# Row stage rewritten as a fully unrolled, software-pipelined schedule, with an even split of the projection columns over PSUM banks and separate semaphores for the hidden-state stores

A Trainium2 kernel in raw Bass, reviewed for correctness before it was run.

## The reference

~~~python
import math, functools
import jax, jax.numpy as jnp
from jax import lax
import numpy as np
D_MODEL = 1024
BATCH = 1
SEQ = 2048
DEPTH = 1
DEC_BATCH = 1
DEC_SEQ = 64
PAST_LEN = 1024
CHUNK = 64
D_CONV = 1024
CONV_W = 31
N_HEADS = 16
N_KV_HEADS = 4
HEAD_DIM = 64
GROUP = N_HEADS // N_KV_HEADS
D_ATTN = N_HEADS * HEAD_DIM
IDX_HEADS = 8
IDX_DIM = 64
TOPK_MAX = 256
N_BUCKETS = 32
MAX_DIST = 128
Q_BLOCK = 128
EPS = 1e-6
SPLITS = (2 * D_CONV, D_CONV, D_ATTN, N_KV_HEADS * HEAD_DIM, N_KV_HEADS * HEAD_DIM, D_ATTN,
          IDX_HEADS * IDX_DIM, IDX_DIM, IDX_HEADS, 2 * D_MODEL)
D_IN = 2 * D_CONV + D_CONV + 2 * D_ATTN + 2 * N_KV_HEADS * HEAD_DIM + IDX_HEADS * IDX_DIM + IDX_DIM + IDX_HEADS + 2 * D_MODEL
kernel_name = 'hybrid_conformer_dsa_stream_step'
def rmsnorm(x, g):
    xf = x.astype(jnp.float32)
    y = xf * lax.rsqrt(jnp.mean(xf * xf, axis=-1, keepdims=True) + EPS)
    return (y * g.astype(jnp.float32)).astype(x.dtype)
def layernorm(x, g, b):
    xf = x.astype(jnp.float32)
    mu = jnp.mean(xf, axis=-1, keepdims=True)
    var = jnp.mean(jnp.square(xf - mu), axis=-1, keepdims=True)
    y = (xf - mu) * lax.rsqrt(var + EPS) * g.astype(jnp.float32) + b.astype(jnp.float32)
    return y.astype(x.dtype)
def split_in(z):
    offs, acc = [], 0
    for s in SPLITS[:-1]:
        acc += s
        offs.append(acc)
    return jnp.split(z, offs, axis=-1)
def t5_bucket(rel):
    nb = N_BUCKETS // 2
    ret = jnp.where(rel > 0, nb, 0)
    n = jnp.abs(rel)
    max_exact = nb // 2
    nf = jnp.maximum(n, 1).astype(jnp.float32)
    large = max_exact + (jnp.log(nf / max_exact) / math.log(MAX_DIST / max_exact) * (nb - max_exact)).astype(jnp.int32)
    large = jnp.minimum(large, nb - 1)
    return ret + jnp.where(n < max_exact, n, large)
def gather_rows(t, idx):
    return jax.vmap(lambda tb, ib: tb[ib])(t, idx)
def attend_block(q, qi, wi, qpos, k_all, v_all, ki_all, kpos, rel_bias, top_k):
    f32 = jnp.float32
    B, Q = q.shape[0], q.shape[1]
    s = jnp.einsum('bqhd,bsd->bqhs', qi.astype(f32), ki_all.astype(f32)) * (IDX_DIM ** -0.5)
    score = jnp.einsum('bqhs,bqh->bqs', jax.nn.relu(s), wi.astype(f32))
    qc = qpos // CHUNK
    admissible = (kpos[None, :] // CHUNK) <= qc[:, None]
    score = jnp.where(admissible[None], score, -jnp.inf)
    _, idx = lax.top_k(score, top_k)
    sel_pos = kpos[idx]
    valid = (sel_pos // CHUNK) <= qc[None, :, None]
    k_sel = gather_rows(k_all, idx).astype(f32)
    v_sel = gather_rows(v_all, idx).astype(f32)
    qg = q.reshape(B, Q, N_KV_HEADS, GROUP, HEAD_DIM).astype(f32)
    logits = jnp.einsum('bqhgd,bqkhd->bqhgk', qg, k_sel) * (HEAD_DIM ** -0.5)
    bias = rel_bias.astype(f32)[t5_bucket(sel_pos - qpos[None, :, None])]
    bias = bias.reshape(B, Q, top_k, N_KV_HEADS, GROUP).transpose(0, 1, 3, 4, 2)
    logits = jnp.where(valid[:, :, None, None, :], logits + bias, -jnp.inf)
    p = jax.nn.softmax(logits, axis=-1)
    o = jnp.einsum('bqhgk,bqkhd->bqhgd', p, v_sel)
    return o.reshape(B, Q, D_ATTN).astype(q.dtype)
def sparse_attention(q, k, v, qi, ki, wi, past, rel_bias):
    B, Lq = q.shape[0], q.shape[1]
    if past is None:
        P = 0
        k_all, v_all, ki_all = k, v, ki
    else:
        k_past, v_past, ki_past = past
        P = k_past.shape[1]
        k_all = jnp.concatenate([k_past.astype(k.dtype), k], axis=1)
        v_all = jnp.concatenate([v_past.astype(v.dtype), v], axis=1)
        ki_all = jnp.concatenate([ki_past.astype(ki.dtype), ki], axis=1)
    Lk = P + Lq
    top_k = min(TOPK_MAX, Lk // 4)
    qpos = P + jnp.arange(Lq, dtype=jnp.int32)
    kpos = jnp.arange(Lk, dtype=jnp.int32)
    attend = functools.partial(attend_block, k_all=k_all, v_all=v_all, ki_all=ki_all,
                               kpos=kpos, rel_bias=rel_bias, top_k=top_k)
    if Lq > Q_BLOCK:
        nb = Lq // Q_BLOCK
        def to_blocks(t):
            return jnp.moveaxis(t.reshape((B, nb, Q_BLOCK) + t.shape[2:]), 1, 0)
        out = lax.map(lambda a: attend(a[0], a[1], a[2], a[3]),
                      (to_blocks(q), to_blocks(qi), to_blocks(wi), qpos.reshape(nb, Q_BLOCK)))
        return jnp.moveaxis(out, 0, 1).reshape(B, Lq, D_ATTN)
    return attend(q, qi, wi, qpos)
def conv_branch(a, conv_prev, conv_w, conv_b, ln_g, ln_b):
    u = a[..., :D_CONV] * jax.nn.sigmoid(a[..., D_CONV:])
    up = jnp.concatenate([conv_prev.astype(u.dtype), u], axis=1)
    y = lax.conv_general_dilated(up, conv_w[:, None, :].astype(u.dtype), window_strides=(1,),
                                 padding='VALID', dimension_numbers=('NWC', 'WIO', 'NWC'),
                                 feature_group_count=D_CONV) + conv_b
    y = jax.nn.silu(layernorm(y, ln_g, ln_b))
    return y, up[:, -(CONV_W - 1):]
def sublayer(x, c, conv_prev, past, rel_bias, ada_w, ada_b, g_pre, g_post, w_in,
             conv_w, conv_b, ln_g, ln_b, w_conv_out, w_attn_out, w_out):
    B, L = x.shape[0], x.shape[1]
    shift, scale, gate = jnp.split(jax.nn.silu(c) @ ada_w + ada_b, 3, axis=-1)
    h = rmsnorm(x, g_pre) * (1 + scale[:, None]) + shift[:, None]
    z = h @ w_in
    a_conv, g_conv, q, k, v, g_attn, qi, ki, wi, gm = split_in(z)
    y_c, conv_new = conv_branch(a_conv, conv_prev, conv_w, conv_b, ln_g, ln_b)
    y_c = (y_c * jax.nn.silu(g_conv)) @ w_conv_out
    q = q.reshape(B, L, N_HEADS, HEAD_DIM)
    k = k.reshape(B, L, N_KV_HEADS, HEAD_DIM)
    v = v.reshape(B, L, N_KV_HEADS, HEAD_DIM)
    qi = qi.reshape(B, L, IDX_HEADS, IDX_DIM)
    wi = wi * (IDX_HEADS ** -0.5)
    o = sparse_attention(q, k, v, qi, ki, wi, past, rel_bias)
    y_a = (o * jax.nn.silu(g_attn)) @ w_attn_out
    gm_c, gm_a = jnp.split(jax.nn.sigmoid(gm), 2, axis=-1)
    y = (gm_c * y_c + gm_a * y_a) @ w_out
    y = rmsnorm(y, g_post)
    return x + gate[:, None] * y, conv_new, k, v, ki
def setup_inputs(seed: int = 0) -> dict:
    key = jax.random.key(seed)
    ks = jax.random.split(key, 22)
    def n(k, shape, s):
        return jax.random.normal(k, shape, jnp.float32) * s
    return {
        'x_prompt': n(ks[0], (BATCH, SEQ, D_MODEL), 1.0),
        'x_sample': n(ks[1], (DEC_BATCH, DEC_SEQ, D_MODEL), 1.0),
        'c_prompt': n(ks[2], (BATCH, D_MODEL), 1.0),
        'c_sample': n(ks[3], (DEC_BATCH, D_MODEL), 1.0),
        'cache_k': n(ks[4], (DEPTH, DEC_BATCH, PAST_LEN, N_KV_HEADS, HEAD_DIM), 1.0),
        'cache_v': n(ks[5], (DEPTH, DEC_BATCH, PAST_LEN, N_KV_HEADS, HEAD_DIM), 1.0),
        'cache_kidx': n(ks[6], (DEPTH, DEC_BATCH, PAST_LEN, IDX_DIM), 1.0),
        'state_conv': n(ks[7], (DEPTH, DEC_BATCH, CONV_W - 1, D_CONV), 0.5),
        'rel_bias': n(ks[8], (N_BUCKETS, N_HEADS), 0.5),
        'ada_w': n(ks[9], (DEPTH, D_MODEL, 3 * D_MODEL), D_MODEL ** -0.5),
        'ada_b': n(ks[10], (DEPTH, 3 * D_MODEL), 0.02),
        'norm_pre': 1.0 + n(ks[11], (DEPTH, D_MODEL), 0.05),
        'norm_post': 1.0 + n(ks[12], (DEPTH, D_MODEL), 0.05),
        'w_in': n(ks[13], (DEPTH, D_MODEL, D_IN), D_MODEL ** -0.5),
        'conv_w': n(ks[14], (DEPTH, CONV_W, D_CONV), CONV_W ** -0.5),
        'conv_b': n(ks[15], (DEPTH, D_CONV), 0.02),
        'conv_ln_g': 1.0 + n(ks[16], (DEPTH, D_CONV), 0.05),
        'conv_ln_b': n(ks[17], (DEPTH, D_CONV), 0.02),
        'w_conv_out': n(ks[18], (DEPTH, D_CONV, D_MODEL), D_CONV ** -0.5),
        'w_attn_out': n(ks[19], (DEPTH, D_ATTN, D_MODEL), D_ATTN ** -0.5),
        'w_out': n(ks[20], (DEPTH, D_MODEL, D_MODEL), D_MODEL ** -0.5),
    }
def reference(x_prompt, x_sample, c_prompt, c_sample, cache_k, cache_v, cache_kidx, state_conv,
              rel_bias, ada_w, ada_b, norm_pre, norm_post, w_in, conv_w, conv_b, conv_ln_g,
              conv_ln_b, w_conv_out, w_attn_out, w_out):
    xp, xs = x_prompt, x_sample
    kp_l, vp_l, kip_l, cp_l = [], [], [], []
    ks_l, vs_l, kis_l, cs_l = [], [], [], []
    for l in range(DEPTH):
        params = (rel_bias, ada_w[l], ada_b[l], norm_pre[l], norm_post[l], w_in[l], conv_w[l],
                  conv_b[l], conv_ln_g[l], conv_ln_b[l], w_conv_out[l], w_attn_out[l], w_out[l])
        zeros_conv = jnp.zeros((xp.shape[0], CONV_W - 1, D_CONV), xp.dtype)
        xp, cp, kp, vp, kip = sublayer(xp, c_prompt, zeros_conv, None, *params)
        xs, cs, kss, vss, kis = sublayer(xs, c_sample, state_conv[l],
                                         (cache_k[l], cache_v[l], cache_kidx[l]), *params)
        kp_l.append(kp); vp_l.append(vp); kip_l.append(kip); cp_l.append(cp)
        ks_l.append(kss); vs_l.append(vss); kis_l.append(kis); cs_l.append(cs)
    return (xp, xs,
            jnp.stack(kp_l), jnp.stack(vp_l), jnp.stack(kip_l), jnp.stack(cp_l),
            jnp.stack(ks_l), jnp.stack(vs_l), jnp.stack(kis_l), jnp.stack(cs_l))
_drawn_inputs = setup_inputs
def setup_inputs(seed=0):
    import zlib
    import numpy as np
    out = dict(_drawn_inputs(seed))
    spreads = {}
    factors = {'conv_b': 3.937, 'conv_ln_b': 5.993}
    for name, (base, spread) in spreads.items():
        noise = np.random.default_rng([zlib.crc32(name.encode()), seed]).standard_normal(out[name].shape)
        drawn = base * np.exp(spread * noise) if base else spread * noise
        out[name] = __import__('jax').numpy.asarray(drawn.astype(out[name].dtype))
    for name, factor in factors.items():
        out[name] = (out[name] * factor).astype(out[name].dtype)
    return out
~~~

## The kernel before

This version passed the check below.

Parts that the change does not touch are left out, as marked.

~~~python
import math
from contextlib import ExitStack
import numpy as np
import concourse.bass as bass
from concourse import mybir
F32 = mybir.dt.float32
F32R = mybir.dt.float32r
BF16 = mybir.dt.bfloat16
F16 = mybir.dt.float16
I32 = mybir.dt.int32
ALU = mybir.AluOpType
ACT = mybir.ActivationFunctionType
AX = mybir.AxisListType
ds = bass.ds
P = 128
D = 1024
KC = D // P
SEQ, DEC, PAST = 2048, 64, 1024
T = SEQ + DEC
NT = SEQ // P
CHUNK = 64
CONV_W = 31
STATE = CONV_W - 1
HEADS, KV, HD = 16, 4, 64
GROUP = HEADS // KV
IH = 8
TOPK = 256
NB = 32
EPS = 1e-6
KEYS = SEQ + PAST + DEC
SKEYS = PAST + DEC
C_A, C_AG, C_GC, C_Q = 0, D, 2 * D, 3 * D
C_K = 4 * D
C_V = C_K + KV * HD
C_GA = C_V + KV * HD
C_QI = C_GA + D
C_KI = C_QI + IH * HD
C_WI = C_KI + HD
C_GM = C_WI + IH
ROWW = 2 * KV * HD + HD + IH
UPAD = STATE + SEQ + STATE + DEC
YW = UPAD - STATE
NEAR = 2 * P
BROW = NEAR + P - 1
NEG = -1e30
LOWEST = -3.0e38
HALVES = ((0, SEQ // 2), (SEQ // 2, SEQ // 2 + DEC))
R_CONV, R_GPRE, R_GPOST, R_LNG, R_LNB, R_CONVB, R_ADAB, R_C, R_STATE = 0, 31, 32, 33, 34, 35, 36, 39, 41
NROWS = R_STATE + STATE
# ... lines 50 to 68 left out
class Memory:
    def __init__(self, nc, ctx):
        self.nc, self.ctx = nc, ctx
        sb = lambda n, s, d=F32: ctx.enter_context(nc.sbuf_tensor(n, s, d))
# ... lines 73 to 82 left out
        self.psum = [ctx.enter_context(nc.psum_tensor(f"psum{i}", [P, 2048], F32)) for i in range(2)]
# ... lines 84 to 86 left out
        ctx.enter_context(nc.sbuf_tensor("arena", [P, size // 4 - 16], F32))
        self.end = self.base + size - 64
    def bank(self, n):
        return self.psum[n // 4][:, (n % 4) * 512:(n % 4 + 1) * 512]
    def layout(self, name, parts):
# ... lines 92 to 98 left out
def setup_stage(nc, mem, x, w, scr):
    with ExitStack() as ctx:
        sem = lambda n: ctx.enter_context(nc.semaphore("setup_" + n))
# ... lines 102 to 107 left out
        NA = 6
# ... lines 109 to 135 left out
        def _(act):
            for g in range(4):
                act.dma_start(xall[:, 4 * g:4 * g + 4, :],
                              x["x_prompt"][0, 512 * g:512 * g + 512, :].rearrange("(i p) d -> p i d", p=P)).then_inc(s_x, 16)
            act.dma_start(xall[0:DEC, NT, :], x["x_sample"][0]).then_inc(s_x, 16)
            act.dma_start(kc[:], x["cache_k"][0, 0].rearrange("(i p) g d -> p i (g d)", p=P)).then_inc(s_cache, 16)
            act.dma_start(kic[:], x["cache_kidx"][0, 0].rearrange("(i p) d -> p i d", p=P)).then_inc(s_cache, 16)
# ... lines 143 to 149 left out
            for i in range(NT + 1):
                if i:
                    act.wait_ge(s_ss, i)
                nc.scalar.activation(squares, xall[:, i, :], ACT.Square, accum_out=ss[:, i:i + 1]).then_inc(s_ss, 1)
            act.wait_ge(s_ms, 1)
            nc.scalar.activation(mem.rstd[:], ss[:], ACT.Sqrt).then_inc(s_sqrt, 1)
            act.wait_ge(s_cte, 6)
            act.dma_start(scr["k"][0:P, SEQ:SEQ + PAST], kct[:, 0, :]).then_inc(s_store, 16)
            act.dma_start(scr["k"][P:2 * P, SEQ:SEQ + PAST], kct[:, 1, :]).then_inc(s_store, 16)
            act.dma_start(scr["ki"][:, SEQ:SEQ + PAST], kict[:]).then_inc(s_store, 16)
            for h in range(HEADS):
                act.wait_ge(s_be, h + 1)
# ... lines 162 to 166 left out
        def _(pool):
            nc.gpsimd.memset(mem.ident[:], 0.0).then_inc(s_ident, 1)
            pool.wait_ge(s_ident, 1)
            nc.gpsimd.affine_select(out=mem.ident[:], in_=mem.ident[:], compare_op=ALU.not_equal, fill=1.0, base=0,
                                    pattern=[[-1, P]], channel_multiplier=1).then_inc(s_ident, 1)
            nc.gpsimd.memset(mem.ones[:], 1.0)
            nc.gpsimd.memset(mem.mean_ones[:], 1.0 / D).then_inc(s_ident, 1)
            w_in = w["w_in"][0].rearrange("(c p) n -> p c n", p=P)
            for j in range(4):
# ... lines 176 to 179 left out
                for col, at, n in cuts:
                    s, e = max(lo, at), min(lo + W4, at + n)
                    if s < e:
                        pool.dma_start(wraw[:, :, s - lo:e - lo], w_in[:, :, col + s - at:col + e - at]).then_inc(s_wraw, 16)
                pool.wait_ge(s_wraw, 16 * (j + 1 if j < 3 else 5))
                nc.gpsimd.tensor_copy(whi[:, :, lo:lo + W4], wraw[:]).then_inc(s_hi, 1)
                pool.wait_ge(s_hi, j + 1)
                nc.gpsimd.tensor_tensor(wlo[:, :, lo:lo + W4], wraw[:], whi[:, :, lo:lo + W4].bitcast(F32),
                                        ALU.subtract).then_inc(s_split, 1)
        @block.vector
        def _(dve):
            nc.vector.memset(xall[DEC:P, NT, :], 0.0).then_inc(s_zero, 1)
            for j in range(2):
                dve.wait_ge(s_vt, j + 1)
                nc.vector.tensor_copy(mem.vecs[:, 4 * j:4 * j + 4, :],
                                      mem.bank(j)[:, 0:4 * NROWS].rearrange("p (c r) -> p c r", c=4)).then_inc(s_vecs, 1)
            nc.vector.tensor_tensor(mem.fold[:], mem.ident[:, 0:HD], mem.ident[:, HD:P], ALU.add).then_inc(s_dve, 1)
            for j in range(6):
                dve.wait_ge(s_ct, j + 1)
# ... lines 199 to 204 left out
            dve.wait_ge(s_sqrt, 1)
            nc.vector.reciprocal(mem.rstd[:], mem.rstd[:]).then_inc(s_dve, 1)
            dve.wait_ge(s_dve, 2)
            nc.vector.tensor_tensor(newton[:], mem.rstd[:], mem.rstd[:], ALU.mult).then_inc(s_dve, 1)
            dve.wait_ge(s_dve, 3)
            nc.vector.tensor_tensor(newton[:], newton[:], ss[:], ALU.mult).then_inc(s_dve, 1)
            dve.wait_ge(s_dve, 4)
            nc.vector.tensor_scalar(newton[:], newton[:], -0.5, 1.5, ALU.mult, ALU.add).then_inc(s_dve, 1)
            dve.wait_ge(s_dve, 5)
            nc.vector.tensor_tensor(mem.rstd[:], mem.rstd[:], newton[:], ALU.mult).then_inc(s_dve, 1)
            dve.wait_ge(s_mm, NA)
            for j in range(3):
# ... lines 217 to 223 left out
            for h in range(HEADS):
                dve.wait_ge(s_b, h + 1)
                if h >= 2:
                    dve.wait_ge(s_bst[h % 2], 16 * (h // 2))
                nc.vector.tensor_copy(brow[:, h % 2, :], mem.bank(5 if h % 2 else 4)[:, 0:BROW]).then_inc(s_be, 1)
            dve.wait_ge(s_dve, 8)
        @block.tensor
# ... lines 231 to 234 left out
                for c in range(4):
                    last = nc.tensor.transpose(mem.bank(j)[:, c * NROWS:(c + 1) * NROWS], rows[:, (4 * j + c) * P:(4 * j + c + 1) * P],
                                               mem.ident[0:NROWS, 0:NROWS])
                last.then_inc(s_vt, 1)
            pe.wait_ge(s_cache, 32)
            for j in range(6):
                if j >= 2:
                    pe.wait_ge(s_cte, j - 1)
                for i in range(4):
                    tile = 4 * (j // 3) + i
                    src = kc[:, tile, (j % 3) * P:(j % 3 + 1) * P] if j % 3 < 2 else kic[:, tile, :]
                    rows_out = P if j % 3 < 2 else HD
                    last = nc.tensor.transpose(mem.bank(2 + j % 2)[0:rows_out, i * P:(i + 1) * P], src, mem.ident[:])
                last.then_inc(s_ct, 1)
            pe.wait_ge(s_silu, 1)
            for j in range(NA):
                pe.wait_ge(s_ada[j % 2], 16 * (j // 2 + 1))
                for f in range(4):
                    col = 2 * (4 * j + f)
                    for c in range(KC):
                        last = nc.tensor.matmul(mem.bank(0)[:, col:col + 2], ada[j % 2][:, c, f * P:(f + 1) * P], silu_c[:, c, :],
                                                start=(c == 0), stop=(c == KC - 1))
                last.then_inc(s_mm, 1)
            pe.wait_ge(s_bias, 32)
            for h in range(HEADS):
                if h >= 2:
                    pe.wait_ge(s_be, h - 1)
                nc.tensor.matmul(mem.bank(5 if h % 2 else 4)[:, 0:BROW], relb[:, h:h + 1].to_broadcast([NB, P]), onehot[:],
                                 start=True, stop=True).then_inc(s_b, 1)
    return xall, whi, wlo
def is_later(before):
    return not isinstance(before, int) or before > 0
def wait_later(engine, sem, count):
    if is_later(count):
        engine.wait_ge(sem, count)
def row_stage(nc, mem, x, out, scr, xall, whi, wlo):
    with ExitStack() as ctx:
        sem = lambda n: ctx.enter_context(nc.semaphore("row_" + n))
        parts = mem.layout("rw", [([P, NT + 1, D], F32), ([P, KC, ROWW], F32R), ([P, KC, ROWW], F32R)]
                           + [([P, D], F32)] * 2 + [([P, KC, P], F32)] * 2 + [([P, KC, P], F32R)] * 4
                           + [([P, ROWW], F32)] * 2 + [([P, 3, P], F32)] * 2)
        xn, h, hhi, hlo, stage, kt = parts[3:5], parts[5:7], parts[7:9], parts[9:11], parts[11:13], parts[13:15]
        s_xn, s_t, s_h, s_hi, s_lo, s_mm, s_stage, s_kt, s_kte = (sem(n) for n in
            ("xn", "t", "h", "hi", "lo", "mm", "stage", "kt", "kte"))
        s_out = [sem("out0"), sem("out1")]
        NOUT = 7
        KVW = 2 * KV * HD
        tr = mem.psum[0][:, 0:D]
        kv = [mem.bank(2), mem.bank(3)]
        kw = [mem.bank(4), mem.bank(5)]
        ktp = mem.bank(6)
        block = ctx.enter_context(nc.Block())
        def tiles(engine, body):
            for b in range(2):
                body(b, b, 0)
            with engine.Fori(1, NT // 2) as i:
                for b in range(2):
                    body(2 * i + b, b, i)
            body(NT, 0, NT // 2)
        @block.scalar
        def _(act):
            nc.scalar.preload_act_table(ACT.Copy)
            def norm(t, b, before):
                if is_later(before):
                    act.wait_ge(s_t, t - 1)
                nc.scalar.activation(xn[b][:], xall[:, ds(t, 1), :], ACT.Copy, scale=mem.rstd[:, ds(t, 1)]).then_inc(s_xn, 1)
            def high(t, b, before):
                act.wait_ge(s_h, t + 1)
                if is_later(before):
                    act.wait_ge(s_mm, t - 1)
                    act.wait_ge(s_out[b], 16 * NOUT * before)
                nc.scalar.copy(hhi[b][:], h[b][:]).then_inc(s_hi, 1)
            norm(0, 0, 0)
            for b in range(2):
                norm(b + 1, 1 - b, b)
                high(b, b, 0)
            with act.Fori(1, NT // 2) as i:
                for b in range(2):
                    norm(2 * i + b + 1, 1 - b, i)
                    high(2 * i + b, b, i)
            high(NT, 0, NT // 2)
        @block.vector
        def _(dve):
            def tile(t, b, before):
                stream = 0 if not (isinstance(t, int) and t == NT) else 1
                dve.wait_ge(s_t, t + 1)
                if is_later(before):
                    dve.wait_ge(s_lo, t - 1)
                for c in range(KC):
                    last = nc.vector.tensor_scalar(h[b][:, c, :], tr[:, c * P:(c + 1) * P], mem.mod_a[:, c, stream:stream + 1],
                                                   mem.mod[:, 0, c, stream:stream + 1], ALU.mult, ALU.add)
                last.then_inc(s_h, 1)
                dve.wait_ge(s_mm, t + 1)
                if is_later(before):
                    dve.wait_ge(s_out[b], 16 * NOUT * before)
                    dve.wait_ge(s_kt, t - 1)
                nc.vector.tensor_copy(stage[b][:, 0:KVW], kv[b]).then_inc(s_stage, 1)
                nc.vector.tensor_copy(stage[b][:, KVW:ROWW], kw[b][:, 0:HD + IH]).then_inc(s_stage, 1)
                nc.vector.tensor_scalar(mem.wi[:, ds(t, 1), :], kw[b][:, HD:HD + IH], IH ** -0.5, None, ALU.mult).then_inc(s_stage, 1)
                dve.wait_ge(s_kt, t + 1)
                nc.vector.tensor_copy(kt[b][:, 0:2, :], ktp[:, 0:2 * P].rearrange("p (c q) -> p c q", c=2)).then_inc(s_kte, 1)
                nc.vector.tensor_copy(kt[b][0:HD, 2, :], ktp[0:HD, 2 * P:3 * P]).then_inc(s_kte, 1)
            tiles(dve, tile)
        @block.gpsimd
        def _(pool):
            def low(t, b, before):
                pool.wait_ge(s_hi, t + 1)
                nc.gpsimd.tensor_tensor(hlo[b][:], h[b][:], hhi[b][:].bitcast(F32), ALU.subtract).then_inc(s_lo, 1)
            tiles(pool, low)
        @block.tensor
        def _(pe):
            def turn(t, b):
                pe.wait_ge(s_xn, t + 1)
                if not (isinstance(t, int) and t == 0):
                    pe.wait_ge(s_h, t)
                for c in range(KC):
                    last = nc.tensor.transpose(tr[:, c * P:(c + 1) * P], xn[b][:, c * P:(c + 1) * P], mem.ident[:])
                last.then_inc(s_t, 1)
            def product(t, b, before):
                pe.wait_ge(s_lo, t + 1)
                if is_later(before):
                    pe.wait_ge(s_stage, 3 * (t - 1))
                for c in range(KC):
                    for lhs, rhs in ((hhi[b], whi), (hhi[b], wlo), (hlo[b], whi)):
                        start, stop = c == 0 and rhs is whi and lhs is hhi[b], c == KC - 1 and lhs is hlo[b]
                        nc.tensor.matmul(kv[b], lhs[:, c, :], rhs[:, c, 0:KVW], start=start, stop=stop)
                        last = nc.tensor.matmul(kw[b][:, 0:HD + IH], lhs[:, c, :], rhs[:, c, KVW:ROWW], start=start, stop=stop)
                last.then_inc(s_mm, 1)
                pe.wait_ge(s_stage, 3 * (t + 1))
                if not (isinstance(t, int) and t == 0):
                    pe.wait_ge(s_kte, 2 * t)
                for c in range(2):
                    nc.tensor.transpose(ktp[:, c * P:(c + 1) * P], stage[b][:, c * P:(c + 1) * P], mem.ident[:])
                nc.tensor.transpose(ktp[0:HD, 2 * P:3 * P], stage[b][:, KVW:KVW + HD], mem.ident[:]).then_inc(s_kt, 1)
            turn(0, 0)
            for b in range(2):
                turn(b + 1, 1 - b)
                product(b, b, 0)
            with pe.Fori(1, NT // 2) as i:
                for b in range(2):
                    turn(2 * i + b + 1, 1 - b)
                    product(2 * i + b, b, i)
            product(NT, 0, NT // 2)
        @block.sync
        def _(sp):
            def store(t, b, before):
                sample = isinstance(t, int) and t == NT
                n = DEC if sample else P
                r = t * P if not sample else SEQ
                rows = ds(t * P, P) if not sample else slice(0, DEC)
                tok = ds(r, n)
                ktok = ds(t * P, P) if not sample else slice(SEQ + PAST, KEYS)
                k_out, v_out, ki_out = ((out["k_sample"], out["v_sample"], out["ki_sample"]) if sample
                                        else (out["k_prompt"], out["v_prompt"], out["ki_prompt"]))
                sp.wait_ge(s_lo, t + 1)
                sp.dma_start(scr["hhi"][:, :, tok], hhi[b][:, :, 0:n].bitcast(F32)).then_inc(s_out[b], 16)
                sp.dma_start(scr["hlo"][:, :, tok], hlo[b][:, :, 0:n].bitcast(F32)).then_inc(s_out[b], 16)
                sp.wait_ge(s_stage, 3 * (t + 1))
                sp.dma_start(k_out[rows, :], stage[b][0:n, 0:KV * HD]).then_inc(s_out[b], 16)
                sp.dma_start(v_out[rows, :], stage[b][0:n, KV * HD:2 * KV * HD]).then_inc(s_out[b], 16)
                sp.dma_start(ki_out[rows, :], stage[b][0:n, KVW:KVW + HD]).then_inc(s_out[b], 16)
                sp.wait_ge(s_kte, 2 * (t + 1))
                sp.dma_start(scr["k"].rearrange("(c p) t -> p c t", p=P)[:, :, ktok], kt[b][:, 0:2, 0:n]).then_inc(s_out[b], 16)
                sp.dma_start(scr["ki"][:, ktok], kt[b][0:HD, 2, 0:n]).then_inc(s_out[b], 16)
            tiles(sp, store)
            sp.wait_ge(s_out[0], 16 * NOUT * (NT // 2 + 1))
            sp.wait_ge(s_out[1], 16 * NOUT * (NT // 2))
class Sections:
    def __init__(self, sections):
        self.sections, self.first = sections, [0]
        for _, steps in sections:
            self.first.append(self.first[-1] + steps)
    def run(self, engine, body, ahead=None, behind=None):
        for k, (section, steps) in enumerate(self.sections):
            if ahead:
                ahead(section, k)
            body(section, 0, self.first[k])
            with engine.Fori(1, steps) as i:
                body(section, i, self.first[k] + i)
            if behind:
                behind(section, k)
class Products:
    def __init__(self, nc, sem, raw, whi, wlo, psum, ones):
        self.ones = ones[:].unsqueeze(2).to_broadcast([P, KC, P])
        self.nc, self.raw, self.whi, self.wlo, self.psum = nc, raw, whi, wlo, psum
        self.s_raw = [sem("raw0"), sem("raw1")]
        self.s_hi, self.s_split, self.s_mm, self.s_read = sem("hi"), sem("split"), sem("mm"), sem("read")
    def load(self, engine, b, before, src):
        if is_later(before):
            engine.wait_ge(self.s_split, 2 * before + b - 1)
        engine.dma_start(self.raw[b][:], src).then_inc(self.s_raw[b], 16)
    def split(self, pool, b, before):
        pool.wait_ge(self.s_raw[b], 16 * before + 16)
        if is_later(before):
            pool.wait_ge(self.s_mm, 2 * before + b - 1)
        self.nc.gpsimd.tensor_tensor(self.whi[b][:], self.raw[b][:], self.ones, ALU.mult).then_inc(self.s_hi, 1)
        pool.wait_ge(self.s_hi, 2 * before + b + 1)
        self.nc.gpsimd.tensor_tensor(self.wlo[b][:], self.raw[b][:], self.whi[b][:].bitcast(F32),
                                     ALU.subtract).then_inc(self.s_split, 1)
    def product(self, pe, b, before, ahi, alo, width):
        pe.wait_ge(self.s_split, 2 * before + b + 1)
        if is_later(before):
            pe.wait_ge(self.s_read, 2 * before + b - 1)
        for c in range(KC):
            for k, (w, a) in enumerate(((self.whi, ahi), (self.whi, alo), (self.wlo, ahi))):
                for at, n in widths(0, width):
                    last = self.nc.tensor.matmul(self.psum[b][:, at:at + n], w[b][:, c, :], a[:, c, at:at + n],
                                                 start=(c == 0 and k == 0), stop=(c == KC - 1 and k == 2))
        last.then_inc(self.s_mm, 1)
def score_stage(nc, mem, w, scr):
    W = HALVES[1][1]
    offs = score_offset(NT)
    with ExitStack() as ctx:
        sem = lambda n: ctx.enter_context(nc.semaphore("qi_" + n))
# ... lines 449 to 478 left out
        def _(act):
            nc.scalar.preload_act_table(ACT.Copy)
            for n in range(8):
                b, (t0, width) = n % 2, HALVES[n // 4]
                act.wait_ge(pr.s_mm, n + 1)
                if n >= 2:
                    act.wait_ge(s_store[b], 16 * (n // 2))
                nc.scalar.copy(stage[b][:, 0:width], psum[b][:, 0:width]).then_inc(pr.s_read, 1)
                act.wait_ge(pr.s_read, n + 1)
                act.dma_start(scr["qi"][(n % 4) * P:(n % 4 + 1) * P, t0:t0 + width], stage[b][:, 0:width]).then_inc(s_store[b], 16)
            for b in range(2):
                act.wait_ge(s_store[b], 16 * 4)
    with ExitStack() as ctx:
        sem = lambda n: ctx.enter_context(nc.semaphore("sc_" + n))
# ... lines 493 to 501 left out
        def _(sp):
            for half in range(2):
                sp.dma_start(ki_raw[half * HD:(half + 1) * HD, :], scr["ki"]).then_inc(s_ki, 16)
            for n, t in enumerate(tiles):
                b = n % 2
                q = P if t < NT else DEC
                if n >= 2:
                    sp.wait_ge(s_lo, n - 1)
                if t == NT:
                    sp.wait_ge(s_pad, 1)
# ... lines 512 to 515 left out
        def _(pool):
            for n, t in enumerate(tiles):
                b = n % 2
                if t == NT:
                    pool.wait_ge(s_lo, n - 1)
                    nc.gpsimd.memset(qraw[b][:, :, DEC:P], 0.0).then_inc(s_pad, 1)
                    pool.wait_ge(s_pad, 1)
                pool.wait_ge(s_q[b], 32 * (n // 2 + 1))
                if n >= 2:
                    pool.wait_ge(s_mm, IH * (n - 1))
                nc.gpsimd.tensor_copy(qhi[b][:], qraw[b][:]).then_inc(s_hi, 1)
                pool.wait_ge(s_hi, n + 1)
                nc.gpsimd.tensor_tensor(qlo[b][:], qraw[b][:], qhi[b][:].bitcast(F32), ALU.subtract).then_inc(s_lo, 1)
        @block.vector
        def _(dve):
            dve.wait_ge(s_ki, 32)
            nc.vector.tensor_copy(ki[:], ki_raw[:]).then_inc(s_kis, 1)
            dve.wait_ge(s_kis, 1)
            nc.vector.tensor_tensor(ki[HD:P, :], ki_raw[HD:P, :], ki[HD:P, :].bitcast(F32), ALU.subtract).then_inc(s_kis, 1)
            count = 0
            for n, t in enumerate(tiles):
                _, width = keys_of(t)
                out = scores[:, score_offset(t):score_offset(t) + width]
                for h in range(IH):
                    dve.wait_ge(s_relu, count + 1)
                    wh = mem.wi[:, t, h:h + 1]
                    if h == 0:
                        nc.vector.tensor_scalar(out, relu[count % 2][:, 0:width], wh, None, ALU.mult).then_inc(s_acc, 1)
                    else:
                        dve.wait_ge(s_acc, count)
# ... lines 546 to 551 left out
        def _(pe):
            pe.wait_ge(s_kis, 2)
            count = 0
            for n, t in enumerate(tiles):
                key0, width = keys_of(t)
                pe.wait_ge(s_lo, n + 1)
                for h in range(IH):
                    if count >= 2:
# ... lines 560 to 579 left out
class Chain:
    def __init__(self, engine, sem, done=0):
        self.engine, self.sem, self.done = engine, sem, done
    def after(self, instruction):
        instruction.then_inc(self.sem, 1)
        self.done += 1
        self.engine.wait_ge(self.sem, self.done)
def select_keys(nc, dve, s_chain, scores, masks, bits, junk, equal, rank):
    tiles = list(range(2, NT + 1))
# ... lines 589 to 605 left out
    with dve.Fori(0, steps) as i:
# ... lines 607 to 616 left out
        nc.vector.tensor_tensor(prefix[:], prefix[:], taken[:], ALU.bitwise_or)
        nc.vector.tensor_scalar(bit[:], bit[:], 1, None, ALU.logical_shift_right).then_inc(s_chain, 1)
        dve.wait_ge(s_chain, done + n + 5)
    chain.done += (n + 5) * steps
# ... lines 621 to 639 left out
def gate_stage(nc, mem, w, scr, scores):
    W = HALVES[1][1]
    total = score_offset(NT) + SKEYS
    with ExitStack() as ctx:
        sem = lambda n: ctx.enter_context(nc.semaphore("gate_" + n))
# ... lines 645 to 683 left out
        def _(sp):
# ... lines 685 to 690 left out
            def u_store(half, row, steps):
                t0, n = HALVES[half]
                sp.wait_ge(s_u, steps)
                sp.dma_start(scr["u"][ds(row, P), t0:t0 + n], ustage[:, 0:n]).then_inc(s_ustore, 16)
            def conv_load(c):
                b = c % 2
# ... lines 697 to 702 left out
                if c < KC:
                    rows = scr["u"][c * P:(c + 1) * P, :]
                    sp.dma_start(u[b][:, STATE:STATE + SEQ], rows[:, 0:SEQ]).then_inc(s_uload[b], 16)
                    sp.dma_start(u[b][:, UPAD - DEC:UPAD], rows[:, SEQ:T]).then_inc(s_uload[b], 16)
            def step(section, i, before):
                half, kind = section
# ... lines 709 to 736 left out
        def _(pool):
            def gated(half, steps):
                n = HALVES[half][1]
                pool.wait_ge(s_ustore, 16 * (steps - 1))
                nc.gpsimd.tensor_tensor(ustage[:, 0:n], stage[0][:, 0:n], stage[1][:, 0:n], ALU.mult).then_inc(s_u, 1)
            def step(section, i, before):
                half, kind = section
# ... lines 744 to 761 left out
        def _(act):
# ... lines 763 to 770 left out
            def step(section, i, before):
# ... lines 772 to 775 left out
                for b in range(2):
                    act.wait_ge(pr.s_mm, 2 * before + b + 1)
                    if kind == "u":
                        if b == 0:
                            act.wait_ge(s_u, u_before[k] + i)
                        nc.scalar.activation(stage[b][:, 0:n], psum[b][:, 0:n], ACT.Copy if b else ACT.Sigmoid).then_inc(pr.s_read, 1)
                        continue
                    act.wait_ge(s_store[b], 16 * (o_before[k] + i))
                    nc.scalar.activation(stage[b][:, 0:n], psum[b][:, 0:n], func, scale=scale).then_inc(pr.s_read, 1)
                    act.wait_ge(pr.s_read, 2 * before + b + 1)
                    act.dma_start(scr[dest][ds((2 * i + b) * P, P), t0:t0 + n], stage[b][:, 0:n]).then_inc(s_store[b], 16)
            sections.run(act, step, ahead=ahead)
            for b in range(2):
                act.wait_ge(s_store[b], 16 * o_before[-1])
        @block.vector
        def _(dve):
# ... lines 792 to 795 left out
            def channels(c, b, before):
                nc.vector.tensor_copy(u[b][:, STATE + SEQ:STATE + SEQ + STATE],
                                      mem.vecs[:, ds(c, 1), R_STATE:R_STATE + STATE].rearrange("p c r -> p (c r)")).then_inc(s_tap, 1)
                vec = lambda r: mem.vecs[:, ds(c, 1), r:r + 1].rearrange("p c r -> p (c r)")
                base = (CONV_W + 1) * c
# ... lines 801 to 816 left out
def norm_stage(nc, mem, out, scr):
    total = score_offset(NT) + SKEYS
    with ExitStack() as ctx:
        sem = lambda n: ctx.enter_context(nc.semaphore("norm_" + n))
        CW = 512
# ... lines 822 to 832 left out
        PER = 8
        @block.sync
        def _(sp):
# ... lines 836 to 838 left out
            for n, (col, tok, width) in enumerate(chunks):
# ... lines 840 to 842 left out
                sp.dma_start(y[b][:, :, 0:width], scr["y"].rearrange("(c p) t -> p c t", p=P)[:, :, col:col + width]).then_inc(s_y[b], 16)
                sp.dma_start(gc[b][:, :, 0:width], scr["gc"].rearrange("(c p) t -> p c t", p=P)[:, :, tok:tok + width]).then_inc(s_gc[b], 16)
            sp.wait_ge(s_st, 2)
            sp.dma_start(out["conv_prompt"], states[:, 0, :]).then_inc(s_tail, 16)
# ... lines 847 to 849 left out
        def _(pool):
            for n, (col, tok, width) in enumerate(chunks):
                b = n % 2
                pool.wait_ge(s_out, n + 1)
                pool.dma_start(scr["c"].rearrange("(c p) t -> p c t", p=P)[:, :, tok:tok + width], y[b][:, :, 0:width]).then_inc(s_store[b], 16)
            for b in range(2):
                pool.wait_ge(s_store[b], 16 * (3 - b))
# ... lines 857 to 892 left out
        def _(dve):
            chain = Chain(dve, s_dve)
            for n, (col, tok, width) in enumerate(chunks):
# ... lines 896 to 915 left out
                dve.wait_ge(s_gc[b], 16 * (n // 2 + 1))
                nc.vector.tensor_tensor(mine, mine, gc[b][:, :, 0:width], ALU.mult).then_inc(s_out, 1)
def attention_stage(nc, mem, x, out, scr, masks):
    total = score_offset(NT) + SKEYS
    NTL = NT + 1
    blocks_of = [-(-keys_of(t)[1] // P) for t in range(NTL)]
    first = [sum(blocks_of[:t]) for t in range(NTL + 1)]
    NBK = first[NTL]
    NE = NTL * GROUP
    VB = (SEQ + PAST) // P + 1
    GW = GROUP * HD
    with ExitStack() as ctx:
        sem = lambda n: ctx.enter_context(nc.semaphore("att_" + n))
# ... lines 929 to 963 left out
        def _(sp):
            sp.wait_ge(s_zero, 5)
            def head(g):
                wait_later(sp, s_kst, 4 * g)
                for half in range(2):
                    sp.dma_start(kraw[half * HD:(half + 1) * HD, :], scr["k"][ds(g * HD, HD), :]).then_inc(s_kv, 16)
                cols = ds(g * HD, HD)
                sp.dma_start(vraw[:, 0:NT, :], out["v_prompt"].rearrange("(i p) d -> p i d", p=P)[:, :, cols]).then_inc(s_kv, 16)
                sp.dma_start(vraw[:, NT:VB - 1, :], x["cache_v"][0, 0].rearrange("(i p) g d -> p i (g d)", p=P)[:, :, cols]).then_inc(s_kv, 16)
                sp.dma_start(vraw[0:DEC, VB - 1, :], out["v_sample"][:, cols]).then_inc(s_kv, 16)
                wait_later(sp, s_near, NE * g)
                sp.dma_start(bias[:], scr["bias"][ds(g * GROUP, GROUP), P - 1:P - 1 + P * (BROW - 1)]
                             .rearrange("h (q r) -> q h r", r=BROW - 1)[:, :, 0:NEAR]).then_inc(s_kv, 16)
                for n in range(NTL + 3):
                    if n < NTL:
                        q = P if n < NT else DEC
                        wait_later(sp, s_qlo, NTL * g + (max(n - 1, 0) if n < NT else 0))
                        for half in range(2):
                            sp.dma_start(qraw[qslot(n)][half * HD:(half + 1) * HD, :, 0:q],
                                         scr["q"][ds(g * GW, GW), n * P:n * P + q].rearrange("(h d) t -> d h t", d=HD)).then_inc(s_q[qslot(n)], 16)
                        wait_later(sp, s_gate, NTL * g + max(n - 2, 0))
                        sp.dma_start(ga[n % 3][:, :, 0:q],
                                     scr["ga"][ds(g * GW, GW), n * P:n * P + q].rearrange("(c p) t -> p c t", p=P)).then_inc(s_ga[n % 3], 16)
                    if n >= 3:
                        m = n - 3
# ... lines 989 to 995 left out
            for b in range(2):
                sp.wait_ge(s_st[b], 16 * KV * len(at_st[b]))
        @block.gpsimd
        def _(pool):
            pool.wait_ge(s_zero, 5)
            def head(g):
                for n in range(NTL):
# ... lines 1003 to 1005 left out
                    wait_later(pool, s_qk, NE * g + GROUP * max(n - 1, 0))
                    nc.gpsimd.tensor_tensor(qhi[n % 2][:], qraw[slot][:], mem.ones[:].unsqueeze(2).to_broadcast([P, GROUP, P]), ALU.mult).then_inc(s_qhi, 1)
                    pool.wait_ge(s_qhi, NTL * g + n + 1)
                    nc.gpsimd.tensor_tensor(qlo[n % 2][:], qraw[slot][:], qhi[n % 2][:].bitcast(F32), ALU.subtract).then_inc(s_qlo, 1)
                    if n == 0:
                        pool.wait_ge(s_kv, 96 * (g + 1))
                    start, width, c0 = near_of(n)
                    for h in range(GROUP):
                        e = GROUP * n + h
                        wait_later(pool, s_tt, NE * g + max(e - 1, 0))
                        o = score_offset(n) + start
                        nc.gpsimd.tensor_tensor(near[e % 2][:, 0:width], bias[:, h, c0:c0 + width], masks[:, o:o + width], ALU.add).then_inc(s_near, 1)
            head(0)
            with pool.Fori(1, KV) as g:
                head(g)
        @block.tensor
        def _(pe):
            def head(g):
                def transposes(n, b):
                    e = first[n] + b
                    if b == 0:
                        pe.wait_ge(s_p, NE * g + GROUP * (n + 1))
                    wait_later(pe, s_lo, NBK * g + max(e - 1, 0))
                    for h in range(GROUP):
                        last = nc.tensor.transpose(ptp[e % 2][:, h * P:(h + 1) * P], prob(n, h)[:, b * P:(b + 1) * P], mem.ident[:])
                    last.then_inc(s_t, 1)
                def values(n, b):
# ... lines 1033 to 1035 left out
                    if b == 0:
                        wait_later(pe, s_ots, NTL * g + n)
                    pe.wait_ge(s_lo, NBK * g + e + 1)
                    nc.tensor.matmul(otp, vst[0:k, v, :], pth[e % 2][0:k, :], start=(b == 0), stop=False)
                    nc.tensor.matmul(otp, vst[0:k, v, :], ptl[e % 2][0:k, :], start=False, stop=(b == blocks_of[n] - 1)).then_inc(s_pv, 1)
# ... lines 1041 to 1079 left out
        def _(act):
            nc.scalar.preload_act_table(ACT.Exp)
            def head(g):
                def step(n, h):
                    if 1 <= n <= NTL:
                        for b in quarter(n - 1, h):
# ... lines 1086 to 1088 left out
                            wait_later(act, s_pv, NBK * g + max(e - 1, 0))
                            nc.scalar.copy(pth[e % 2][0:k, :], ptp[e % 2][0:k, :]).then_inc(s_hi, 1)
                    if n < NTL:
                        if h == 0:
# ... lines 1093 to 1102 left out
        def _(dve):
            nc.vector.memset(qraw[2][:, :, DEC:P], 0.0).then_inc(s_zero, 1)
            nc.vector.memset(vraw[DEC:P, VB - 1, :], 0.0).then_inc(s_zero, 1)
            for b in range(3):
                nc.vector.memset(ga[b][:], 0.0).then_inc(s_zero, 1)
# ... lines 1108 to 1166 left out
def branch_stage(nc, mem, w, scr):
    W = HALVES[1][1]
    STEPS = KC // 2
    runs = [(half, branch) for half in range(2) for branch in range(2)]
    source, weight = ("c", "a"), ("w_conv_out", "w_attn_out")
    with ExitStack() as ctx:
        sem = lambda n: ctx.enter_context(nc.semaphore("br_" + n))
# ... lines 1174 to 1279 left out
def output_stage(nc, mem, x, w, out, scr):
    with ExitStack() as ctx:
        sem = lambda n: ctx.enter_context(nc.semaphore("out_" + n))
# ... lines 1283 to 1292 left out
        HW = D // 2
        PER = 7
# ... lines 1295 to 1434 left out
SCRATCH = {"k": (KV * HD, KEYS), "ki": (HD, KEYS), "bias": (HEADS, P * BROW), "hhi": (P, KC, T), "hlo": (P, KC, T),
           "qi": (IH * HD, T), "q": (D, T), "u": (D, T), "y": (D, YW), "gm": (2 * D, T), "gc": (D, T), "ga": (D, T),
           "c": (D, T), "a": (D, T), "m": (D, T), "m2": (D, T)}
INPUTS = ["x_prompt", "x_sample", "c_prompt", "c_sample", "cache_k", "cache_v", "cache_kidx", "state_conv", "rel_bias",
          "ada_w", "ada_b", "norm_pre", "norm_post", "w_in", "conv_w", "conv_b", "conv_ln_g", "conv_ln_b",
          "w_conv_out", "w_attn_out", "w_out"]
OUTPUTS = [("y_prompt", (1, SEQ, D), (SEQ, D)), ("y_sample", (1, DEC, D), (DEC, D)),
# ... lines 1442 to 1445 left out
def kernel(**inputs):
# ... lines 1447 to 1451 left out
    given = {name[3:-5]: nc.dram_tensor(name, a.shape, mybir.dt.from_np(a.dtype), kind="ExternalInput").ap()
             for name, a in arrays.items()}
    out = {}
    for name, shape, _ in OUTPUTS:
        ap = nc.dram_tensor(f"out_{name}_dram", shape, F32, kind="ExternalOutput").ap()
        out[name] = (ap[0, 0].rearrange("t g d -> t (g d)") if len(shape) == 5 else ap[0, 0] if len(shape) == 4 else ap[0])
    scratch = {name: nc.dram_tensor(f"scratch_{name}", shape, F32, kind="Internal").ap() for name, shape in SCRATCH.items()}
# ... lines 1459 to 1462 left out
~~~

## The change

The row stage normalises each of the 17 token tiles, splits the result into high and low parts, projects it to k, v, ki and wi, and stores the rows, the transposed keys and the split hidden state. The change unrolls the tile loop and skews it. Normalisation and the first transposes run two tiles ahead, while the key transposes trail by one tile, so TensorE does not sit waiting for the eviction of the tile it has just computed. The 584 output columns are cut into two equal halves of 292 in place of 512 and 72. The hidden-state stores get their own semaphores, so of all the stores ScalarE waits only for these.

~~~diff
--- before.py
+++ after.py
@@ -276,130 +276,150 @@
         xn, h, hhi, hlo, stage, kt = parts[3:5], parts[5:7], parts[7:9], parts[9:11], parts[11:13], parts[13:15]
         s_xn, s_t, s_h, s_hi, s_lo, s_mm, s_stage, s_kt, s_kte = (sem(n) for n in
             ("xn", "t", "h", "hi", "lo", "mm", "stage", "kt", "kte"))
         s_out = [sem("out0"), sem("out1")]
-        NOUT = 7
+        s_hid = [sem("hid0"), sem("hid1")]
+        NOUT = 5
         KVW = 2 * KV * HD
+        HALF = ROWW // 2
+        WI = KVW + HD
+        NTL = NT + 1
         tr = mem.psum[0][:, 0:D]
-        kv = [mem.bank(2), mem.bank(3)]
-        kw = [mem.bank(4), mem.bank(5)]
+        zs = [[mem.bank(2 + 2 * b + k)[:, 0:HALF] for k in range(2)] for b in range(2)]
         ktp = mem.bank(6)
         block = ctx.enter_context(nc.Block())
-        def tiles(engine, body):
-            for b in range(2):
-                body(b, b, 0)
-            with engine.Fori(1, NT // 2) as i:
-                for b in range(2):
-                    body(2 * i + b, b, i)
-            body(NT, 0, NT // 2)
         @block.scalar
         def _(act):
             nc.scalar.preload_act_table(ACT.Copy)
-            def norm(t, b, before):
-                if is_later(before):
+            def norm(t):
+                if t >= 2:
                     act.wait_ge(s_t, t - 1)
-                nc.scalar.activation(xn[b][:], xall[:, ds(t, 1), :], ACT.Copy, scale=mem.rstd[:, ds(t, 1)]).then_inc(s_xn, 1)
-            def high(t, b, before):
+                nc.scalar.activation(xn[t % 2][:], xall[:, t, :], ACT.Copy, scale=mem.rstd[:, t:t + 1]).then_inc(s_xn, 1)
+            def high(t):
                 act.wait_ge(s_h, t + 1)
-                if is_later(before):
+                if t >= 2:
                     act.wait_ge(s_mm, t - 1)
-                    act.wait_ge(s_out[b], 16 * NOUT * before)
-                nc.scalar.copy(hhi[b][:], h[b][:]).then_inc(s_hi, 1)
-            norm(0, 0, 0)
-            for b in range(2):
-                norm(b + 1, 1 - b, b)
-                high(b, b, 0)
-            with act.Fori(1, NT // 2) as i:
-                for b in range(2):
-                    norm(2 * i + b + 1, 1 - b, i)
-                    high(2 * i + b, b, i)
-            high(NT, 0, NT // 2)
+                    act.wait_ge(s_hid[t % 2], 32 * (t // 2))
+                nc.scalar.copy(hhi[t % 2][:], h[t % 2][:]).then_inc(s_hi, 1)
+            for t in range(2):
+                norm(t)
+            for t in range(NTL):
+                high(t)
+                if t + 2 < NTL:
+                    norm(t + 2)
+        @block.gpsimd
+        def _(pool):
+            for t in range(NTL):
+                pool.wait_ge(s_hi, t + 1)
+                nc.gpsimd.tensor_tensor(hlo[t % 2][:], h[t % 2][:], hhi[t % 2][:].bitcast(F32), ALU.subtract).then_inc(s_lo, 1)
         @block.vector
         def _(dve):
-            def tile(t, b, before):
-                stream = 0 if not (isinstance(t, int) and t == NT) else 1
+            def modulate(t):
+                stream = 0 if t < NT else 1
                 dve.wait_ge(s_t, t + 1)
-                if is_later(before):
+                if t >= 2:
                     dve.wait_ge(s_lo, t - 1)
                 for c in range(KC):
-                    last = nc.vector.tensor_scalar(h[b][:, c, :], tr[:, c * P:(c + 1) * P], mem.mod_a[:, c, stream:stream + 1],
+                    last = nc.vector.tensor_scalar(h[t % 2][:, c, :], tr[:, c * P:(c + 1) * P], mem.mod_a[:, c, stream:stream + 1],
                                                    mem.mod[:, 0, c, stream:stream + 1], ALU.mult, ALU.add)
                 last.then_inc(s_h, 1)
+            def evict(t):
+                b = t % 2
                 dve.wait_ge(s_mm, t + 1)
-                if is_later(before):
-                    dve.wait_ge(s_out[b], 16 * NOUT * before)
+                if t >= 2:
+                    dve.wait_ge(s_out[b], 16 * NOUT * (t // 2))
                     dve.wait_ge(s_kt, t - 1)
-                nc.vector.tensor_copy(stage[b][:, 0:KVW], kv[b]).then_inc(s_stage, 1)
-                nc.vector.tensor_copy(stage[b][:, KVW:ROWW], kw[b][:, 0:HD + IH]).then_inc(s_stage, 1)
-                nc.vector.tensor_scalar(mem.wi[:, ds(t, 1), :], kw[b][:, HD:HD + IH], IH ** -0.5, None, ALU.mult).then_inc(s_stage, 1)
+                for k in range(2):
+                    nc.vector.tensor_copy(stage[b][:, k * HALF:(k + 1) * HALF], zs[b][k]).then_inc(s_stage, 1)
+                nc.vector.tensor_scalar(mem.wi[:, t, :], zs[b][1][:, WI - HALF:ROWW - HALF], IH ** -0.5, None, ALU.mult).then_inc(s_stage, 1)
+            def keys(t):
                 dve.wait_ge(s_kt, t + 1)
-                nc.vector.tensor_copy(kt[b][:, 0:2, :], ktp[:, 0:2 * P].rearrange("p (c q) -> p c q", c=2)).then_inc(s_kte, 1)
-                nc.vector.tensor_copy(kt[b][0:HD, 2, :], ktp[0:HD, 2 * P:3 * P]).then_inc(s_kte, 1)
-            tiles(dve, tile)
-        @block.gpsimd
-        def _(pool):
-            def low(t, b, before):
-                pool.wait_ge(s_hi, t + 1)
-                nc.gpsimd.tensor_tensor(hlo[b][:], h[b][:], hhi[b][:].bitcast(F32), ALU.subtract).then_inc(s_lo, 1)
-            tiles(pool, low)
+                nc.vector.tensor_copy(kt[t % 2][:, 0:2, :], ktp[:, 0:2 * P].rearrange("p (c q) -> p c q", c=2)).then_inc(s_kte, 1)
+                nc.vector.tensor_copy(kt[t % 2][0:HD, 2, :], ktp[0:HD, 2 * P:3 * P]).then_inc(s_kte, 1)
+            modulate(0)
+            modulate(1)
+            for t in range(NTL):
+                evict(t)
+                if t + 2 < NTL:
+                    modulate(t + 2)
+                if t >= 1:
+                    keys(t - 1)
+            keys(NT)
         @block.tensor
         def _(pe):
-            def turn(t, b):
+            def turn(t):
                 pe.wait_ge(s_xn, t + 1)
-                if not (isinstance(t, int) and t == 0):
+                if t >= 1:
                     pe.wait_ge(s_h, t)
                 for c in range(KC):
-                    last = nc.tensor.transpose(tr[:, c * P:(c + 1) * P], xn[b][:, c * P:(c + 1) * P], mem.ident[:])
+                    last = nc.tensor.transpose(tr[:, c * P:(c + 1) * P], xn[t % 2][:, c * P:(c + 1) * P], mem.ident[:])
                 last.then_inc(s_t, 1)
-            def product(t, b, before):
+            def product(t):
+                b = t % 2
                 pe.wait_ge(s_lo, t + 1)
-                if is_later(before):
+                if t >= 2:
                     pe.wait_ge(s_stage, 3 * (t - 1))
                 for c in range(KC):
                     for lhs, rhs in ((hhi[b], whi), (hhi[b], wlo), (hlo[b], whi)):
                         start, stop = c == 0 and rhs is whi and lhs is hhi[b], c == KC - 1 and lhs is hlo[b]
-                        nc.tensor.matmul(kv[b], lhs[:, c, :], rhs[:, c, 0:KVW], start=start, stop=stop)
-                        last = nc.tensor.matmul(kw[b][:, 0:HD + IH], lhs[:, c, :], rhs[:, c, KVW:ROWW], start=start, stop=stop)
+                        for k in range(2):
+                            last = nc.tensor.matmul(zs[b][k], lhs[:, c, :], rhs[:, c, k * HALF:(k + 1) * HALF], start=start, stop=stop)
                 last.then_inc(s_mm, 1)
+            def keys(t):
+                b = t % 2
                 pe.wait_ge(s_stage, 3 * (t + 1))
-                if not (isinstance(t, int) and t == 0):
+                if t >= 1:
                     pe.wait_ge(s_kte, 2 * t)
                 for c in range(2):
                     nc.tensor.transpose(ktp[:, c * P:(c + 1) * P], stage[b][:, c * P:(c + 1) * P], mem.ident[:])
                 nc.tensor.transpose(ktp[0:HD, 2 * P:3 * P], stage[b][:, KVW:KVW + HD], mem.ident[:]).then_inc(s_kt, 1)
-            turn(0, 0)
-            for b in range(2):
-                turn(b + 1, 1 - b)
-                product(b, b, 0)
-            with pe.Fori(1, NT // 2) as i:
-                for b in range(2):
-                    turn(2 * i + b + 1, 1 - b)
-                    product(2 * i + b, b, i)
-            product(NT, 0, NT // 2)
+            turn(0)
+            turn(1)
+            for t in range(NTL):
+                product(t)
+                if t + 2 < NTL:
+                    turn(t + 2)
+                if t >= 1:
+                    keys(t - 1)
+            keys(NT)
         @block.sync
         def _(sp):
-            def store(t, b, before):
-                sample = isinstance(t, int) and t == NT
+            def hidden(t):
+                b = t % 2
+                n = P if t < NT else DEC
+                tok = slice(t * P, t * P + n)
+                sp.wait_ge(s_lo, t + 1)
+                sp.dma_start(scr["hhi"][:, :, tok], hhi[b][:, :, 0:n].bitcast(F32)).then_inc(s_hid[b], 16)
+                sp.dma_start(scr["hlo"][:, :, tok], hlo[b][:, :, 0:n].bitcast(F32)).then_inc(s_hid[b], 16)
+            def rows(t):
+                b = t % 2
+                sample = t == NT
                 n = DEC if sample else P
-                r = t * P if not sample else SEQ
-                rows = ds(t * P, P) if not sample else slice(0, DEC)
-                tok = ds(r, n)
-                ktok = ds(t * P, P) if not sample else slice(SEQ + PAST, KEYS)
+                at = slice(0, DEC) if sample else slice(t * P, (t + 1) * P)
                 k_out, v_out, ki_out = ((out["k_sample"], out["v_sample"], out["ki_sample"]) if sample
                                         else (out["k_prompt"], out["v_prompt"], out["ki_prompt"]))
-                sp.wait_ge(s_lo, t + 1)
-                sp.dma_start(scr["hhi"][:, :, tok], hhi[b][:, :, 0:n].bitcast(F32)).then_inc(s_out[b], 16)
-                sp.dma_start(scr["hlo"][:, :, tok], hlo[b][:, :, 0:n].bitcast(F32)).then_inc(s_out[b], 16)
                 sp.wait_ge(s_stage, 3 * (t + 1))
-                sp.dma_start(k_out[rows, :], stage[b][0:n, 0:KV * HD]).then_inc(s_out[b], 16)
-                sp.dma_start(v_out[rows, :], stage[b][0:n, KV * HD:2 * KV * HD]).then_inc(s_out[b], 16)
-                sp.dma_start(ki_out[rows, :], stage[b][0:n, KVW:KVW + HD]).then_inc(s_out[b], 16)
+                sp.dma_start(k_out[at, :], stage[b][0:n, 0:KV * HD]).then_inc(s_out[b], 16)
+                sp.dma_start(v_out[at, :], stage[b][0:n, KV * HD:2 * KV * HD]).then_inc(s_out[b], 16)
+                sp.dma_start(ki_out[at, :], stage[b][0:n, KVW:KVW + HD]).then_inc(s_out[b], 16)
+            def columns(t):
+                b = t % 2
+                n = P if t < NT else DEC
+                to = slice(t * P, t * P + n) if t < NT else slice(SEQ + PAST, KEYS)
                 sp.wait_ge(s_kte, 2 * (t + 1))
-                sp.dma_start(scr["k"].rearrange("(c p) t -> p c t", p=P)[:, :, ktok], kt[b][:, 0:2, 0:n]).then_inc(s_out[b], 16)
-                sp.dma_start(scr["ki"][:, ktok], kt[b][0:HD, 2, 0:n]).then_inc(s_out[b], 16)
-            tiles(sp, store)
-            sp.wait_ge(s_out[0], 16 * NOUT * (NT // 2 + 1))
-            sp.wait_ge(s_out[1], 16 * NOUT * (NT // 2))
+                sp.dma_start(scr["k"].rearrange("(c p) t -> p c t", p=P)[:, :, to], kt[b][:, 0:2, 0:n]).then_inc(s_out[b], 16)
+                sp.dma_start(scr["ki"][:, to], kt[b][0:HD, 2, 0:n]).then_inc(s_out[b], 16)
+            hidden(0)
+            for t in range(NTL):
+                if t >= 1:
+                    columns(t - 1)
+                rows(t)
+                if t + 1 < NTL:
+                    hidden(t + 1)
+            columns(NT)
+            for b in range(2):
+                sp.wait_ge(s_out[b], 16 * NOUT * (NT // 2 + 1 - b))
+                sp.wait_ge(s_hid[b], 32 * (NT // 2 + 1 - b))
 class Sections:
     def __init__(self, sections):
         self.sections, self.first = sections, [0]
         for _, steps in sections:
~~~

## The check

The check is the build for the chip, then a run in the instruction-level simulator with its race detector on. The run must end, and the outputs must be finite and agree with the reference within bounds. The ways it can end:

A. it passes
B. a data race: two accesses to the same memory (SBUF, PSUM or DRAM) that nothing orders, a PSUM bank conflict among them
C. a semaphore race: a wait that different increments can meet, or an increment or clear that is not ordered with a wait and can change what the wait sees
D. deadlock or hang: instructions wait on each other for ever, whether the build finds the cycle, the simulator stops, or the run times out
E. NaN or inf turns up in an output or on the way
F. wrong values: finite, but they differ from the reference by more than the check allows
G. a read of memory that was never written or still holds another tile's data, or an access out of bounds
H. the build refuses the kernel: no space, an operand or instruction that the hardware rules do not allow, or a check of the builder such as low-precision accumulation
I. the chip stops the program with an error

## The review, before the run

Notation: NT = 16, NTL = 17, ROWW = 584, HALF = 292, WI = 576.

**Shapes and columns.**
- `zs[b][k]` is banks 2 and 3 for b = 0 and banks 4 and 5 for b = 1, clear of `tr` (0, 1) and `ktp` (6).
- 292 fp32 columns fit one bank. Each half has its own bank, so the two `start` flags do not clear each other's bits.
- `zs[b][1][:, WI - HALF:ROWW - HALF]` is columns 284:292, the eight wi values.
- Stage columns 0:292 and 292:584 rebuild the old k, v, ki, wi order.
- The sample tile writes tokens 2048:2112 and key columns 3072:3136, both in bounds.

**Buffer reuse.**
- `xn[t % 2]`: `norm(t)` waits for `s_t` ≥ t-1, which is `turn(t-2)`. Safe.
- `tr`: `turn(t)` waits for `s_h` ≥ t, so `modulate(t-1)` has read it. Safe.
- `h`: `modulate(t)` waits for `s_lo` ≥ t-1. `low(t-2)` has read it by then, and so has `high(t-2)`, through `s_hi`.
- `hhi`: `high(t)` waits for `s_mm` ≥ t-1 and `act.wait_ge(s_hid[t % 2], 32 * (t // 2))`. With two stores of 16 per tile, t = 4 needs 64, which is exactly tiles 0 and 2. `hidden(t)` needs `s_lo` ≥ t+1, so it cannot contribute early.
- `hlo`: GpSimd waits for `s_hi` ≥ t+1 and inherits both of those waits from ScalarE.
- `zs[b]`: `product(t)` waits for `s_stage` ≥ 3(t-1). `evict` still makes three increments, two copies and the wi scaling.
- `stage[b]`: `evict(t)` waits for `16 * NOUT * (t // 2)` and `s_kt` ≥ t-1. NOUT = 5 matches three stores in `rows` plus two in `columns`. `rows(t)` needs `evict(t)`, so the total is unambiguous.
- `kt[b]`: DVE `keys(t)` has no DMA wait of its own, but `evict(t)` comes earlier on the same engine and already waited for `columns(t-2)`.
- `ktp`: PE `keys(t)` waits for `s_kte` ≥ 2t. Safe.

**Deadlock.** The new order is the place that deserves the least trust.
- PE runs `product(t)`, `turn(t+2)`, `keys(t-1)`. DVE runs `evict(t)`, `modulate(t+2)`, `keys(t-1)`.
- `turn(t+2)` needs `norm(t+2)`, which follows `high(t)` on ScalarE, and `modulate(t+1)`, from DVE's previous trip.
- `evict(t)` needs `columns(t-2)`. SP issues that after `rows(t-2)` and `hidden(t-1)`. It needs DVE `keys(t-2)`, which ran in DVE trip t-1, and PE `keys(t-2)`, which ran in PE trip t-1 before `product(t)`.
- `high(t)` needs `hidden(t-2)`. SP reaches that after `columns(t-4)` and `rows(t-3)`, both from trip t-3 of the compute engines.
- Start: `turn(1)` needs `norm(1)` and `modulate(0)`, and `modulate(1)` needs `turn(1)`.
- End: the closing `keys(NT)` on both engines and `columns(NT)` drain the last tile.
- Every dependency points to earlier work, so there is no cycle.

**Bank conflicts.** While DVE evicts `zs[b]`, PE may write `zs[1-b]`, `tr` or `ktp`. The last two are gated by `s_h` and `s_kte`. In the PSUM page of the Trainium skill the hazard is per bank and quadrant, and no two engines meet in one bank here.

**Final waits.** `s_out` reaches 720 and 640, and `s_hid` reaches 288 and 256. The formulas with `NT // 2 + 1 - b` give those values. Every compute semaphore's last increment is consumed by a wait.

**Uninitialised reads.** All 292 columns of each bank are written on 128 partitions, and the ki part of `ktp` and `kt` is read only on `0:HD`.

**Numerics and build.** The three split products, their order over c, and the start and stop conditions are unchanged. The fp32r slices start at even, 16-byte-aligned offsets. The SBUF layout is unchanged, and only two semaphores are added.

Chances: A 93%, B 2%, C 1%, D 1%, E 0.5%, F 1%, G 0.5%, H 1%, I 0%.

Forecast: A.

## The result

The version passed the check. It also gave the right result on a Trainium2 chip.

## Why

The outcome agrees with the static trace. Each reused buffer is covered by waits for its readers, at the write itself or inherited from an earlier wait, and each final store total waited for equals the total issued.

**The store counts.** Moving the two hidden-state stores onto `s_hid` required `NOUT` to fall from 7 to 5. Three stores in `rows` and two in `columns` add 5 × 16 = 80 to `s_out[b]` per tile.
- `evict(2)` waits for `16 * NOUT * (t // 2)` = 80, which is all of tile 0. Tile 2 cannot contribute early, because `rows(2)` waits for `s_stage` ≥ 9 and those increments come from `evict(2)` itself.
- Had `NOUT` stayed at 7, `evict(2)` would have waited for 112 with only 80 on offer, and the run would have hung (not run).
- The final waits fit 9 even and 8 odd tiles: 720 and 640 on `s_out`, 288 and 256 on `s_hid`.

**The hidden-state buffers.** `act.wait_ge(s_hid[t % 2], 32 * (t // 2))` holds `high(t)` until both stores of tile t-2 and all earlier tiles of that parity have landed. `act.wait_ge(s_mm, t - 1)` covers the matmuls that read the same buffer.
- GpSimd has neither wait. It writes `hlo` only after `pool.wait_ge(s_hi, t + 1)`, so it inherits both through ScalarE.
- A wait of 16 per tile in place of 32 would have let `high` overwrite `hhi` before both stores were known to be done (not run).

**The trailing key transposes.** `keys(t-1)` now runs after `product(t)` on TensorE, so `stage[b]` lives longer.
- `dve.wait_ge(s_kt, t - 1)` in `evict(t)` makes the overwrite wait for the transposes of tile t-2, the previous use of the same buffer.
- `ktp` is a single bank. `pe.wait_ge(s_kte, 2 * t)` keeps TensorE out until both copies of the previous tile are done.
- `kt[b]` has no DMA wait in DVE's `keys(t)`. It is safe because `evict(t)` precedes it on the same engine and waited for all five stores of tile t-2. Two of those are the `columns` stores that read `kt[b]`.

**The run-ahead.** `turn(t+2)` needs `norm(t+2)` and, through `pe.wait_ge(s_h, t)`, `modulate(t+1)`.
- ScalarE runs `norm(t+2)` after `high(t)`, which `product(t)` already needed through `s_lo`.
- DVE runs `modulate(t+1)` in trip t-1 (for t = 0, in the prologue), before `evict(t)`.
- In the prologue, TensorE's `turn(1)` waits for `modulate(0)`, which stands before DVE's `modulate(1)`. `modulate(1)` in turn waits for `turn(1)`, so no cycle arises.
- If DVE ran `keys(t)` straight after `evict(t)`, ahead of `modulate(t+2)`, DVE would wait for TensorE's `keys(t)`. That stands after `product(t+1)` and `turn(t+3)` in TensorE's order. `turn(t+3)` waits for `modulate(t+2)`, which would stand behind DVE's wait, so the two would hang (not run).

**The column split.** Each 292-column half has its own bank, so a `start` on one half cannot clear the other's bits. The wi slice 284:292 of the second half is global columns 576:584. The per-element order of the three split products is unchanged.

The evidence is one passing check and one right result on a chip. No run with a wait removed is shown, so whether each wait is strictly needed rests on reading. Speed is not shown either, so whether the new schedule helps is open.

## On a chip

A simulator pass leaves open how the DMA stores finish on silicon. According to the Trainium skill, page "DMA: Bandwidth & Descriptors", a store from the SP queue can raise its semaphore before its data has landed, so only the full count proves completion. In the row stage, each wait on `s_out` and `s_hid` is for the full total of the stores that could have been issued on that semaphore by then, and the version did give the right result on a Trainium2 chip.

## The review in hindsight

The forecast was right. The deciding step was the deadlock section, which set the per-trip order of TensorE beside that of DVE and placed `evict(t)`'s need for `columns(t-2)` in SP's order as well. The result bears out the conclusion that "Every dependency points to earlier work".

The store-count step mattered as much. It gave the three stores in `rows` plus two in `columns` as the reason for `NOUT = 5`, and ruled out early contributions because `rows(t)` needs `evict(t)`. The `kt[b]` step found protection that is not written where the buffer is written.

One small gap remains. The review argued that the order chosen has no cycle, but did not say that it depends on DVE's `keys(t)` not standing ahead of `modulate(t+2)`, which the one-tile lag ensures. By the same reading, `keys(t-1)` could stand ahead of `modulate(t+2)` without a cycle, since `turn(t+2)` needs only `modulate(t+1)` (not run).

## What to carry to other kernels

When a loop is skewed into a software pipeline, write out the per-trip order of every engine and check that the work each wait needs, and all that stands before that work in its engine's order, can finish without anything that stands behind the wait. When stores move from one semaphore to another, recount the increments per tile and every multiple waited for, the final drain included. Where a buffer has no wait at its write, look for an earlier wait on the same engine, or one inherited through another engine's semaphore, that covers every reader of its previous contents.
